# A change to a kernel

A Trainium2 kernel in Tile. Each change is traced through the code before it is run; then its result is given, and at the end why.

## The inputs

From the reference program:

~~~python
D_MODEL = 1024
BATCH = 1
SEQ = 256
DEPTH = 2
GRID_W = 64
CTX_LEN = 256
HEAD_DIM = 128
FNET_GROUPS = 4
FNET_GROUP_DIM = 64
FNET_WIDTH = FNET_GROUPS * FNET_GROUP_DIM
GQA_Q_HEADS = 6
GQA_KV_HEADS = 2
GQA_GROUP = GQA_Q_HEADS // GQA_KV_HEADS
AB_IN_WIDTH = FNET_WIDTH + (GQA_Q_HEADS + 2 * GQA_KV_HEADS) * HEAD_DIM
AB_OUT_WIDTH = FNET_WIDTH + GQA_Q_HEADS * HEAD_DIM
ROPE_THETA = 10000.0
Q_BLOCK = 128
NA_HEADS = 8
NA_WIDTH = NA_HEADS * HEAD_DIM
NA_KH = 8
NA_KW = 16
NA_ROWS_PER_BLOCK = Q_BLOCK // GRID_W
NEG_INF = -1e30
N_EXPERTS = 64
TOP_K = 8
EXPERT_DIM = 256
SHARED_DIM = 256
ROUTE_SCALE = 2.5
MOE_BLOCK = 128
DN_ALPHA = (2 * DEPTH) ** 0.25
DN_BETA = (8 * DEPTH) ** -0.25
N_EVEN = (DEPTH + 1) // 2
N_ODD = DEPTH // 2
LN_EPS = 1e-6
RMS_EPS = 1e-6
kernel_name = "hybrid_fourier_gqa_natten_moe_deepnorm"
_drawn_inputs = setup_inputs
def setup_inputs(seed: int = 0) -> dict:
    key = jax.random.key(seed)
    ks = iter(jax.random.split(key, 32))
    D = D_MODEL
    def nrm(shape, scale):
        return jax.random.normal(next(ks), shape, jnp.float32) * scale
    return {
        "x": nrm((BATCH, SEQ, D), 1.0),
        "c": nrm((BATCH, D), 1.0),
        "ctx": nrm((BATCH, CTX_LEN, D), 1.0),
        "c_ctx": nrm((D,), 1.0),
        "w_mod": nrm((DEPTH, D, 6 * D), 0.5 * D ** -0.5),
        "b_mod": nrm((DEPTH, 6 * D), 0.02),
        "ln1_g": 1.0 + nrm((DEPTH, D), 0.05),
        "ln1_b": nrm((DEPTH, D), 0.02),
        "ln2_g": 1.0 + nrm((DEPTH, D), 0.05),
        "ln2_b": nrm((DEPTH, D), 0.02),
        "ab_w_in": nrm((N_EVEN, D, AB_IN_WIDTH), D ** -0.5),
        "ab_w_fnet": nrm((N_EVEN, FNET_GROUPS, FNET_GROUP_DIM, FNET_GROUP_DIM), FNET_GROUP_DIM ** -0.5),
        "ab_q_norm": 1.0 + nrm((N_EVEN, HEAD_DIM), 0.05),
        "ab_k_norm": 1.0 + nrm((N_EVEN, HEAD_DIM), 0.05),
        "ab_w_out": nrm((N_EVEN, AB_OUT_WIDTH, D), AB_OUT_WIDTH ** -0.5 * DN_BETA),
        "na_w_in": nrm((N_ODD, D, 3 * NA_WIDTH), D ** -0.5),
        "na_rpb": nrm((N_ODD, NA_HEADS, 2 * NA_KH - 1, 2 * NA_KW - 1), 0.5),
        "na_w_out": nrm((N_ODD, NA_WIDTH, D), NA_WIDTH ** -0.5 * DN_BETA),
        "moe_w_router": nrm((DEPTH, D, N_EXPERTS), D ** -0.5),
        "moe_bias": nrm((DEPTH, N_EXPERTS), 0.01),
        "moe_w_gate": nrm((DEPTH, N_EXPERTS, D, EXPERT_DIM), D ** -0.5),
        "moe_w_up": nrm((DEPTH, N_EXPERTS, D, EXPERT_DIM), D ** -0.5),
        "moe_w_down": nrm((DEPTH, N_EXPERTS, EXPERT_DIM, D), EXPERT_DIM ** -0.5 * DN_BETA),
        "sh_w_gate": nrm((DEPTH, D, SHARED_DIM), D ** -0.5),
        "sh_w_up": nrm((DEPTH, D, SHARED_DIM), D ** -0.5),
        "sh_w_down": nrm((DEPTH, SHARED_DIM, D), SHARED_DIM ** -0.5 * DN_BETA),
    }
def setup_inputs(seed=0):
    import zlib
    import numpy as np
    out = dict(_drawn_inputs(seed))
    spreads = {}
    factors = {'ctx': 3.64, 'ab_q_norm': 8.0, 'ab_k_norm': 8.0, 'na_rpb': 8.0}
    for name, (base, spread) in spreads.items():
        noise = np.random.default_rng([zlib.crc32(name.encode()), seed]).standard_normal(out[name].shape)
        drawn = base * np.exp(spread * noise) if base else spread * noise
        out[name] = __import__('jax').numpy.asarray(drawn.astype(out[name].dtype))
    for name, factor in factors.items():
        out[name] = (out[name] * factor).astype(out[name].dtype)
    return out
~~~

## The kernel

This version passes the check below. Parts that the changes do not touch are left out, as marked.

~~~python
import math
from contextlib import ExitStack
from itertools import chain
import numpy as np
import concourse.bass as bass
import concourse.tile as tile
from concourse import mybir
from concourse.bass import ds
from concourse._compat import with_exitstack
F32 = mybir.dt.float32
F32R = mybir.dt.float32r
BF = mybir.dt.bfloat16
I32 = mybir.dt.int32
AF = mybir.ActivationFunctionType
OP = mybir.AluOpType
# ... lines 16 to 20 left out
HD = 128
NE = 64
NJ = 8
# ... lines 24 to 26 left out
SCALE = HD ** -0.5
# ... lines 28 to 32 left out
SG = 8
class Plan:
    def __init__(self, layer):
        self.rank, self.cap, self.jobs = [], [], []
        if layer == 0:
# ... lines 38 to 50 left out
            units = [["big"] * 6, ["trio"] * 11, ["pair"] * 8]
            n = [len(u) for u in units]
            done = [0, 0, 0]
# ... lines 54 to 91 left out
def tile_block(ctx: ExitStack, tc: tile.TileContext, I, out):
    nc = tc.nc
    V, A, G, T, S = nc.vector, nc.scalar, nc.gpsimd, nc.tensor, nc.sync
    const = ctx.enter_context(tc.tile_pool(name="const", bufs=1))
    wp = ctx.enter_context(tc.tile_pool(name="wp", bufs=1))
    keep = ctx.enter_context(tc.tile_pool(name="keep", bufs=1))
    pp = ctx.enter_context(tc.tile_pool(name="pp", bufs=8, space=PSUM))
    dp = ctx.enter_context(tc.tile_pool(name="dp", bufs=1, space=DRAM))
    def bank(dt=F32):
        return pp.tile([128, 512], dt, name="bank", tag="bank")
    def w16(shape, name="w16", dt=F32):
        return wp.tile(shape, dt, name=name, tag="w16", bufs=4)
    def w8(shape, name="w8"):
        return wp.tile(shape, F32, name=name, tag="w8", bufs=3)
    def k4(shape, name="k4", dt=F32):
        return keep.tile(shape, dt, name=name, tag="k4", bufs=NK4)
    def k2(shape, name="k2", dt=F32):
        return keep.tile(shape, dt, name=name, tag="k2", bufs=5)
    def t8(shape, name="t8", dt=F32R):
        return keep.tile(shape, dt, name=name, tag="t8", bufs=4)
# ... lines 112 to 115 left out
    def split(o_h, o_l, src, eng=V):
        A.copy(o_h, src)
        eng.tensor_sub(o_l, src, o_h.bitcast(F32))
    def mm3(p, xh, xl, wh, wl, first, last):
        T.matmul(p, xh, wh, start=first, stop=False)
        T.matmul(p, xl, wh, start=False, stop=False)
        T.matmul(p, xh, wl, start=False, stop=last)
    class Stream:
        def __init__(self, ahead):
            self.items, self.n_load, self.n_work, self.ahead = [], 0, 0, ahead
        def add(self, load, work):
            self.items.append([load, work, None])
        def tick(self, n=1):
            while n > 0:
                if self.n_work == len(self.items):
                    return
                n -= self.items[self.n_work][0] is not None
                while self.n_load < min(self.n_work + self.ahead, len(self.items)):
                    it_ = self.items[self.n_load]
                    it_[2] = it_[0] and it_[0]()
                    self.n_load += 1
                it_ = self.items[self.n_work]
                it_[1](it_[2])
                it_[2] = None
                self.n_work += 1
        def drain(self):
            self.tick(len(self.items))
    wm = [w16([128, NJ, 512])]
    S.dma_start(wm[0], I["w_mod"].rearrange("l (j p) n -> l p j n", p=128)[0, :, :, 0:512])
    ident = const.tile([128, 128], F32, name="ident")
# ... lines 146 to 158 left out
    G.iota(it, pattern=[[1, 512]], base=-int(FAR), channel_multiplier=0, allow_small_or_imprecise_dtypes=True)
    ib = const.tile([128, 160], BF, name="ib")
    G.iota(ib, pattern=[[1, 160]], base=1, channel_multiplier=0, allow_small_or_imprecise_dtypes=True)
    pid = const.tile([128, 1], F32, name="pid")
    G.iota(pid, pattern=[[1, 1]], base=0, channel_multiplier=1, allow_small_or_imprecise_dtypes=True)
    dif = k2([128, 128], "dif")
    G.iota(dif, pattern=[[1, 128]], base=0, channel_multiplier=-1, allow_small_or_imprecise_dtypes=True)
    ub = const.tile([128, 128], BF, name="ub")
    V.tensor_scalar(ub, dif, 0.0, None, op0=OP.is_gt)
# ... lines 168 to 189 left out
    mwt = I["w_mod"].rearrange("l (j p) n -> l p j n", p=128)
    acol, bcol = {}, {}
# ... lines 192 to 194 left out
    for l in range(2):
        raw.append(const.tile([128, 7, 2, NJ], F32, name=f"raw{l}"))
# ... lines 197 to 205 left out
        par.append(const.tile([128, 10, NJ], F32, name=f"par{l}"))
# ... lines 207 to 213 left out
    def mod_mm(p, w, js):
        for j in js:
            g = j % 4
            T.matmul(p[32 * g:32 * g + 32], scT[:, j, :], w[:, j - js[0], :], start=j < 4, stop=j >= 4,
                     tile_position=(0, 32 * g))
    pend_mod = []
    def mod_flush():
        for f in pend_mod:
            f()
        pend_mod.clear()
    def mod_columns(l, s, p):
        m = k2([128, 512], "mods")
        A.copy(m, p)
        def later():
            q = bank()
            for k in range(4):
                T.matmul(q[:, 2 * k:2 * k + 2], m[:, k * 128:k * 128 + 128], sel, start=True, stop=True)
            V.tensor_copy(raw[l][:, s // 2, :, (s % 2) * 4:(s % 2) * 4 + 4],
                          q[:, :8].rearrange("p (k s) -> p s k", s=2))
        pend_mod.append(later)
    def mod_affine(l):
        a = const.tile([128, 2, NJ], F32, name=f"acol{l}")
        b = const.tile([128, 2, NJ], F32, name=f"bcol{l}")
        both_ = lambda k: par[l][:, k, None, :].to_broadcast([128, 2, NJ])
        V.tensor_add(b, raw[l][:, 0], both_(0))
        V.tensor_add(a, raw[l][:, 1], both_(1))
        V.tensor_scalar(a, a, 1.0, None, op0=OP.add)
        if l:
            tb = const.tile([128, 2, NJ], F32, name=f"tb{l}")
            V.tensor_mul(tb, a, both_(9))
            V.tensor_add(b, b, tb)
            V.tensor_mul(a, a, both_(8))
        acol[l], bcol[l] = a, b
    def mod_rows(l):
        r = raw[l]
        both_ = lambda k: par[l][:, k, None, :].to_broadcast([128, 2, NJ])
        V.tensor_add(r[:, 2:6], r[:, 2:6], par[l][:, 2:6, None, :].to_broadcast([128, 4, 2, NJ]))
        V.scalar_tensor_tensor(r[:, 6], r[:, 4], 1.0, both_(7), op0=OP.add, op1=OP.mult)
        V.tensor_add(r[:, 3], r[:, 3], r[:, 6])
        V.scalar_tensor_tensor(r[:, 4], r[:, 4], 1.0, both_(6), op0=OP.add, op1=OP.mult)
        V.tensor_scalar(r[:, 6], par[l][:, 6:8], ALPHA, None, op0=OP.mult)
        def later():
            p = bank()
            T.transpose(p[:80, :128], r[:, 2:7].rearrange("p a s j -> p (a s j)"), ident)
            o = k2([128, 128], "rowo")
# ... lines 259 to 269 stand in the diff
                if h == 0:
                    stt["p"] = bank()
                mod_mm(stt["p"], w, range(4 * h, 4 * h + 4))
                mod_flush()
                if h == 1:
                    mod_columns(l, s, stt["p"])
# ... lines 276 to 284 stand in the diff
        st.add(None, last)
    def modrow(l, nm, s):
        o = MODROW[nm] + (8 * s if nm in ("g1", "B2", "A2", "g2") else 0)
        return rows(rowsd[l, o:o + 8].rearrange("j p -> (j p)"), 128)
    def make_hT(l):
        hh, hl = [[t8([128, 4, 512], "hT") for _ in range(2)] for _ in range(2)]
        ps = {}
        def turn(j):
            ps[j] = bank()
            for t in range(4):
                T.transpose(ps[j][:, t * 128:t * 128 + 128], xt[t][:, j * 128:j * 128 + 128], ident)
        def scale(j):
            p = ps.pop(j)
            f = k2([128, 512], "hTf")
            A.activation(f[:, :256], p[:, :256], AF.Identity, bias=bcol[l][:, 0, j:j + 1], scale=acol[l][:, 0, j:j + 1])
            V.tensor_scalar(f[:, 256:], p[:, 256:], acol[l][:, 1, j:j + 1], bcol[l][:, 1, j:j + 1],
# ... lines 301 to 306 stand in the diff
        V.tensor_scalar(v, v, 0.5, None, op0=OP.mult)
        for _ in range(3):
            V.tensor_mul(t, y, y)
            V.tensor_mul(t, t, v)
            V.scalar_tensor_tensor(y, t, 1.5, y, op0=OP.subtract, op1=OP.mult)
    class Stats:
        def __init__(self, pool, n, bufs=1):
            self.mv = pool.tile([128, n, 2], F32, name="mv", tag=f"mv{n}", bufs=bufs)
            self.rs = pool.tile([128, 3, n], F32, name="rs", tag=f"rs{n}", bufs=bufs)
            self.pool, self.n = pool, n
        def of(self, xs):
            for t, x in enumerate(xs):
                st = self.pool.tile([128, 2, 6], F32, name="st", tag="st", bufs=2)
                for k in range(2):
                    V.bn_stats(st[:, k], x[:, k * 512:k * 512 + 512])
                V.bn_aggr(self.mv[:, t], st.rearrange("p a b -> p (a b)"))
            V.tensor_scalar(self.rs[:, 1], self.mv[:, :, 1], EPS, None, op0=OP.add)
# ... lines 324 to 327 left out
    def softmax(p, nk, mixp, scale, bias=None):
        ps = k2([128, 512], "ps")
        if bias is not None:
            V.tensor_add(p[:, :256], p[:, :256], bias)
        mx = mixp.tile([128, 4], F32, name="mx", tag="mx", bufs=6)
        V.reduce_max(mx[:, 0:1], p[:, :nk], axis=AX.X)
        V.tensor_scalar(mx[:, 1:2], mx[:, 0:1], -scale, None, op0=OP.mult)
        A.activation(ps[:, :nk], p[:, :nk], AF.Exp, bias=mx[:, 1:2], scale=scale, accum_out=mx[:, 2:3])
        V.reciprocal(mx[:, 3:4], mx[:, 2:3])
        V.tensor_scalar(ps[:, :nk], ps[:, :nk], mx[:, 3:4], None, op0=OP.mult)
        return ps
    def transpose_P(ps, nk, PT, q0):
        n = nk // 128
        p = bank()
        for k in range(n):
            T.transpose(p[:, k * 128:k * 128 + 128], ps[:, k * 128:k * 128 + 128], ident)
        A.copy(PT[:, :n, q0:q0 + 128], p[:, :nk].rearrange("p (n q) -> p n q", q=128))
    def w_parts(shape, src, eng=V):
        wh, wl = k4(shape, "wh", F32R), k4(shape, "wl", F32R)
# ... lines 347 to 349 left out
    def prefetch(w, jj, eng=V):
        ready_parts[id(w), jj] = w_parts([128, 2, 512], w[:, jj:jj + 2, :], eng)
    def project(w, out_mm, tick, n=4, eng=V, nxt=None):
        ps = [bank() for _ in range(n)]
        for jj in range(0, NJ, 2):
            if (id(w), jj) not in ready_parts:
                prefetch(w, jj, eng)
            wh, wl = ready_parts.pop((id(w), jj))
            if nxt:
                if jj + 2 < NJ:
                    prefetch(w, jj + 2, eng)
                elif nxt() is not None:
                    prefetch(nxt(), 0, eng)
            for i in range(n):
                for j in range(2):
                    out_mm(ps[i], i, jj + j, wh[:, j], wl[:, j])
            tick()
        return ps
    def token_major(h):
        def f(p, i, j, wh, wl):
            sl = slice(i * 128, i * 128 + 128)
            mm3(p, h(0, j, sl), h(1, j, sl), wh, wl, j == 0, j == NJ - 1)
        return f
    def channel_major(h, n):
        def f(p, i, j, wh, wl):
            c = slice(i * 128, i * 128 + 128)
            xh, xl = h(0, j, slice(0, n)), h(1, j, slice(0, n))
            mm3(p[:, :n], wh[:, c], wl[:, c], xh, xl, j == 0, j == NJ - 1)
        return f
    def w_out_stream(st, wo, store):
        W = wo.rearrange("(j p) n -> p j n", p=128)
        def item(n, h):
            def load():
                w = w8([128, 4, 512])
                S.dma_start(w, W[:, 4 * h:4 * h + 4, n * 512:n * 512 + 512])
                return w
            def work(w):
                if h == 0:
                    store[n] = [w16([128, NJ, 512], "wo", F32R) for _ in range(2)]
                for q in range(2):
                    sl = slice(4 * h + 2 * q, 4 * h + 2 * q + 2)
                    split(store[n][0][:, sl], store[n][1][:, sl], w[:, 2 * q:2 * q + 2], G)
            return load, work
        for n in range(2):
            for h in range(2):
                st.add(*item(n, h))
    def mixer_ab(mp, st):
        W = I["ab_w_in"][0].rearrange("(j p) n -> p j n", p=128)
        ws = {}
        def load_w(n, k):
            if k == 0:
                ws[n] = w16([128, NJ, 512])
            S.dma_start(ws[n][:, 2 * k:2 * k + 2], W[:, 2 * k:2 * k + 2, n * 512:n * 512 + 512])
        for s in range(1, 4):
            wm.append(w16([128, NJ, 512]))
            S.dma_start(wm[s], mwt[0, :, :, s * 512:s * 512 + 512])
        xt.extend(load_x(t) for t in range(4))
        for k in range(4):
# ... lines 408 to 417 stand in the diff
        prefetch(ws[2], 0)
        for j in range(4):
            turn(j)
            scale(j)
        gn = mp.tile([128, 2, 128], F32, name="gn")
        for q, nm in enumerate(("ab_q_norm", "ab_k_norm")):
            ap = I[nm][0]
            G.dma_start(gn[:, q], bass.AP(tensor=ap.tensor, offset=ap.offset, ap=[[0, 128], [1, 128]]))
        cs = k2([128, 2, 2, 128], "cs")
        G.dma_start(cs, I["rope"].rearrange("(t p) k d -> p t k d", p=128))
        cg = k4([128, 2, 2, 2, 128], "cg")
        gsw = gn.rearrange("p q (h a i) -> p q h a i", h=2, a=2)
        for t in range(2):
            G.tensor_mul(cg[:, t, 0], gn, cs[:, t, 0:1].to_broadcast([128, 2, 128]))
            for q in range(2):
                d = cg[:, t, 1, q].rearrange("p (h a i) -> p h a i", h=2, a=2)
                c_ = cs[:, t, 1].rearrange("p (h a i) -> p h a i", h=2, a=2)
# ... lines 435 to 442 stand in the diff
        vf = [k4([128, 4, 256], "vf") for _ in range(2)]
        def heads(x, s, q, h0):
            n = 2
            x = x.rearrange("p t (h d) -> p t h d", d=128)
            t1, t2 = [k2([128, 2, n, 128], "tt") for _ in range(2)]
            rr = mp.tile([128, 3, 4], F32, name="rr", tag="rr", bufs=6)
            r0, r1, r2 = [rr[:, k, :2 * n] for k in range(3)]
            for t in range(2):
                for k in range(n):
                    A.activation(t1[:, t, k], x[:, t, k], AF.Square, accum_out=rr[:, 1, t * n + k:t * n + k + 1])
            V.tensor_scalar(r1, r1, 1.0 / HD, EPS, op0=OP.mult, op1=OP.add)
# ... lines 454 to 456 left out
            if s == 0:
                for t in range(2):
                    G.tensor_mul(t1[:, t], x[:, t], cg[:, t, 0, q][:, None, :].to_broadcast([128, n, 128]))
# ... lines 460 to 467 left out
            def later():
                p = bank()
                for i in range(2):
                    for t in range(2):
                        T.transpose(p[:, i * 256 + t * 128:i * 256 + t * 128 + 128], x[:, t, i], ident)
                A.copy(qkT[h0 // 2][:, :, s * 256:s * 256 + 256], p.rearrange("p (h q) -> p h q", h=2))
            return later
        def part(n, steps):
            steps = iter(steps)
            ps = project(ws[n], token_major(h), lambda: next(steps)(), nxt=lambda: ws.get(n - 1))
            c0, nh = ((256, 2), (0, 4), (0, 2))[n]
            pj = [k4([128, 2, 512], "pj") for _ in range(2)] if nh == 4 else k4([128, 4, 256], "pj")
            xs = pj if nh == 4 else [pj[:, 0:2], pj[:, 2:4]]
            for t in range(4):
                A.copy(xs[t // 2][:, t % 2], ps[t][:, c0:c0 + nh * 128])
                if n == 0:
                    A.copy(vf[0][:, t], ps[t][:, :256])
                elif n == 2:
                    A.copy(vf[1][:, t], ps[t][:, 256:])
            return [lambda k=k, o=o: heads(xs[k][:, :, o * 128:o * 128 + 256], k, int(n == 2), (0, 2, 6)[n] + o)
                    for k in range(2) for o in range(0, nh, 2)]
        def fourier_0():
# ... lines 490 to 495 left out
            for hf in range(2):
                A.activation(bd[64 * hf:64 * hf + 64, :, :, 64 * hf:64 * hf + 64],
                             p[64 * hf:64 * hf + 64, 0:256].rearrange("p (k g d) -> p k g d", k=2, g=2), AF.Copy,
                             scale=1.0 / 128.0)
# ... lines 500 to 512 left out
        PTs = {}
# ... lines 514 to 519 left out
        def attend(h, s, t, ps):
            n = 4 if s == 0 else 2
            if t == 0:
                PTs[0] = k4([128, 4, 256], "PT")
            PT = PTs[0]
            transpose_P(ps, n * 128, PT, t * 128)
            if t == 0:
                return
            def later():
                p = bank()
                for k in range(n):
                    T.matmul(p[:, :256], vf[1][:, 4 - n + k, (h // 3) * 128:(h // 3) * 128 + 128], PT[:, k, :],
                             start=k == 0, stop=k == n - 1)
                j, sl = 2 + h, slice(s * 256, s * 256 + 256)
                split(yh[j // 4][:, j % 4, sl], yl[j // 4][:, j % 4, sl], p[:, :256])
            return later
        units = [(h, s, t) for h in (2, 3, 4, 5, 0, 1) for s in range(2) for t in range(2)]
        def attention(extra):
            sms, late = {}, None
            for i in range(len(units) + 3):
                if i < len(units):
                    sms[i] = score(*units[i])
                for f in extra.get(i, ()):
                    f()
                if i >= 2 and i % 3 != 1:
                    st.tick()
                if late:
                    late()
                late = None
                if 2 <= i < len(units) + 2:
                    late = attend(*units[i - 2], sms.pop(i - 2))
                yield
        def steps(*fs):
# ... lines 553 to 557 left out
        def hT(*js):
            return [f for j in js for f in (lambda: turn(j), lambda: scale(j))]
        def loads(n):
            return [[lambda k=k: load_w(n, k)] for k in range(4)]
        def pre(fs, k, out):
            return lambda: out.append(fs[k]())
# ... lines 564 to 566 left out
        lk = part(2, steps(hT(4) + hT(5) + l1[0], hT(6) + hT(7) + l1[1], l1[2], l1[3]))
        xt.clear()
        l0 = loads(0)
        lq = part(1, steps(l0[0] + [pre(lk, 0, o1)], [run(o1, 0), pre(lk, 1, o1)] + l0[1], [run(o1, 1)] + l0[2], l0[3]))
        yh, yl = [[t8([128, 4, 512], "yT") for _ in range(2)] for _ in range(2)]
        lq[0], lq[1] = (lambda f: lambda: o2.append(f()))(lq[0]), lq[1]
        lq[0]()
        ex = {}
        att = attention(ex)
        lq0 = part(0, steps([pre(lq, 1, o2), run(o2, 0), pre(lq, 2, o2)], [run(o2, 1), run(o2, 2), pre(lq, 3, o2)],
                            [run(o2, 3), lambda: next(att)], [lambda: next(att)]))
        o3.append(lq0[0]())
        o3.append(lq0[1]())
        fc = k4([128, 1024], "fc")
        dft = fc[:, 0:1024].rearrange("p (t n) -> p t n", t=2)
        cw = k4([128, 1024], "cw")
        cd = cw[:64, 0:128].rearrange("p (k b) -> p k b", k=2)
        wf = cw[:64, 128:384].rearrange("p (g b) -> p g b", g=4)
        bd = cw[:, 512:1024].rearrange("p (k g n) -> p k g n", k=2, g=2)
        S.dma_start(dft, I["dft"].rearrange("(t p) n -> p t n", p=128))
        G.dma_start(cd, I["dftc"].rearrange("k a b -> a k b"))
        G.dma_start(wf, I["ab_w_fnet"][0].rearrange("g a b -> a g b"))
        G.memset(bd, 0.0)
        ex.update({4: [o3[0], fourier_0], 6: [o3[1]], 8: [lambda: fourier_a(0)], 10: [lambda: fourier_b(0)],
                   12: [lambda: fourier_a(1)], 14: [lambda: fourier_b(1)]})
        for k in range(4):
            ex.setdefault(4 * k + 3, []).append(wos.tick)
# ... lines 594 to 692 stand in the diff
        if l == 0:
            xt.append(load_x(t))
        x = xt[t]
        for n in range(2):
            sl = slice(n * 512, n * 512 + 512)
            tmp = k2([128, 512], "tmp")
            V.tensor_mul(tmp, ps[n], g1[:, sl])
            V.scalar_tensor_tensor(x[:, sl], x[:, sl], ALPHA, tmp, op0=OP.mult, op1=OP.add)
        mu, rs = Stats(mp, 1, 2).of([x])[0]
        h2 = k4([128, D], "h2")
        V.scalar_tensor_tensor(h2, x, mu, A2, op0=OP.subtract, op1=OP.mult)
        hp = k4([128, NJ, 128], "hp")
        V.scalar_tensor_tensor(hp.rearrange("t j p -> t p j"), h2.rearrange("t (p j) -> t p j", j=NJ), rs,
                               B2.rearrange("t (p j) -> t p j", j=NJ), op0=OP.mult, op1=OP.add)
        nm = mp.tile([128, 1], F32, name="nm", tag="nm", bufs=2)
        V.tensor_scalar(nm, mu, rs, -1.0, op0=OP.mult, op1=OP.mult)
        A.activation(x, x, AF.Identity, bias=nm, scale=rs)
        G.tensor_mul(x, x, lg)
        G.tensor_add(x, x, lb)
        S.dma_start(h2d[t * 128:t * 128 + 128, :], hp.rearrange("t j p -> t (j p)"))
        if l == 0:
            S.dma_start(xd[t * 128:t * 128 + 128, :], x)
        return hp
    def transpose_h2(hp):
        hT = k4([128, NJ, 128], "h2T")
        for q in range(2):
            p = bank()
            for j in range(4):
                T.transpose(p[:, j * 128:j * 128 + 128], hp[:, q * 4 + j], ident)
            A.copy(hT[:, q * 4:q * 4 + 4], p.rearrange("p (j q) -> p j q", j=4))
# ... lines 723 to 729 stand in the diff
        def load_gu(g_ap, u_ap):
            w = w16([128, 2, NJ, FF])
            S.dma_start(w[:, 0], g_ap.rearrange("o (p j) n -> p (o j) n", j=NJ))
            S.dma_start(w[:, 1], u_ap.rearrange("o (p j) n -> p (o j) n", j=NJ))
            return w
        def load_dn(d_ap, tile=w8):
            w = tile([128, 2, D])
            S.dma_start(w, d_ap.rearrange("o (p j) n -> p (o j) n", j=2))
            return w
        def expert(c):
            e = ds(S.value_load(ordi[0:1, c:c + 1], min_val=0, max_val=NE - 1), 1)
# ... lines 741 to 743 left out
        S.dma_start(cst, I[f"cols{l}"])
        jm = mp.tile([128, NJOB[l], 3], F32, name="jm")
        S.dma_start(jm, I[f"jmask{l}"])
        rw = k2([128, NJ, NE], "rw")
        S.dma_start(rw, I["moe_w_router"][l].rearrange("(p j) n -> p j n", j=NJ))
        rb = mp.tile([128, NE], F32, name="rb")
        S.dma_start(rb, bass.AP(tensor=I["moe_bias"].tensor, offset=I["moe_bias"][l].offset, ap=[[0, 128], [1, NE]]))
        sh = []
        for nm in ("sh_w_gate", "sh_w_up"):
            w = w8([128, NJ, FF])
            S.dma_start(w, I[nm][l].rearrange("(p j) n -> p j n", j=NJ))
            sh.append(w)
        shared = [[lambda j: sh[0][:, j, :], lambda j: sh[1][:, j, :]], load_dn(I["sh_w_down"][l:l + 1])]
        M = mp.tile([128, nt, NE], BF, name="M")
        wT = k2([64, 4, 128], "wT")
        h2T = []
        def route(t, hp):
            h2T.append(transpose_h2(hp))
            if l:
                h2p[t] = [k4([128, NJ, 128], "h2p", F32R) for _ in range(2)]
                A.copy(h2p[t][0], hp)
                G.tensor_sub(h2p[t][1], hp, h2p[t][0].bitcast(F32))
# ... lines 766 to 858 left out
        def slots(j0, j1):
# ... lines 860 to 880 left out
            sl = mp.tile([128, SG, 5], F32, name="sl", tag="sl", bufs=1)
# ... lines 882 to 891 left out
        def act_T(a, passes):
# ... lines 893 to 900 left out
            hl = [mp.tile([128, 2, 128], F32R, name="aT" + n, tag="k1", bufs=4) for n in "hl"]
# ... lines 902 to 966 left out
        after = []
# ... lines 968 to 1032 left out
        add = {0: lambda t, r, p: V.tensor_add(acc[t][:, r], acc[t][:, r], p)}
# ... lines 1034 to 1048 left out
        def overflow():
# ... lines 1050 to 1054 left out
            for t in range(nt):
                T.matmul(p[:NE, 0:1], OV[:, t], onesb[:, 0:1], start=t == 0, stop=t == nt - 1)
# ... lines 1057 to 1064 left out
            V.tensor_scalar(rk[:, 4:5], p[:NE, 0:1], -FAR, None, op0=OP.add)
            V.tensor_sub(rk[:, 5:6], rk[:, 4:5], rk[:, 3:4])
            V.tensor_copy(nbk, p[0:1, 1:2])
            ind = k2([64, 2, MAXB], "ind")
# ... lines 1069 to 1078 left out
            V.tensor_scalar(nbase, it[:, :MAXB], FAR, None, op0=OP.add)
            V.tensor_sub(nbase, nbase, p[:, 128:128 + MAXB])
            V.tensor_scalar(nbase, nbase, 128.0, None, op0=OP.mult)
            yield
        passes = [3 if l == 0 and len(sg_) == 1 else 4 for sg_ in jobs]
        grp, sc = [], iter(())
        n_piece = -(-2 * nt // GRP)
        over = overflow()
        LA = 3 if l == 0 else 2
        with tc.manual_schedule(engines={mybir.EngineType.SP, mybir.EngineType.PE}):
            hps, h2p = {}, {}
            rw_ = {}
            lgb = [modrow(l, nm, 0) for nm in ("lg", "lb")]
# ... lines 1092 to 1098 stand in the diff
                    route_T(t - 2)
                hps[t] = norm_h2(l, t, ps, rw_, mp)
            have = {}
            for c in range(NS):
                w = load_gu(I["moe_w_gate"][l, c:c + 1], I["moe_w_up"][l, c:c + 1])
                have[c] = [[lambda j, w=w: w[:, :, j, :]],
                           load_dn(I["moe_w_down"][l, c:c + 1], lambda shape: t8(shape, "dn", F32)), w]
            shs = [shared_expert(t) for t in range(nt)]
            def sh_step(*ts):
                for t in ts:
                    next(shs[t], None)
# ... lines 1110 to 1112 left out
            def slots_until(j):
                while ready[0] < min(j, njob):
                    next(more)
            xs = {}
            if l == 0:
                sh_step(0, 1, 0)
                route(3, hps.pop(3))
                route_T(2)
                sh_step(1, 0, 2)
                next(rank)
# ... lines 1123 to 1126 left out
                next(rank)
                sh_step(3)
                next(rank)
                sh_step(2)
                tr = slots_T(xgs[0], passes[0])
                xs[0] = next(tr)
                for _ in tr:
                    pass
                next(rank)
# ... lines 1136 to 1150 left out
            for j in range(njob):
# ... lines 1152 to 1163 left out
                ws = [have[sg_[0]] for sg_ in segs]
# ... lines 1165 to 1176 left out
                if l:
                    next(rank, None)
                    if j == 1:
                        gm = gather_mm(2)
                        both(xs, 2, next(gm))
                        next(gm)
                    next(gm, None)
                else:
                    if j + 2 < njob:
                        gather(xgs[j % 2], idx[:, j + 2:j + 3])
                    if j + 1 < njob:
                        tr = slots_T(xgs[(j + 1) % 2], passes[j + 1])
                        xs[j + 1] = next(tr)
                        next(tr)
                for _ in range(n_piece // 2):
                    next(sc, None)
                aT = act_T(a, passes[j])
                if l == 0:
                    next(tr, None)
                if l == 0 and j == 0:
                    sh_step(3)
                for _ in range(n_piece - n_piece // 2):
                    next(sc, None)
                ps = down3(aT, ws[0]) if passes[j] == 3 else down(aT, ws, segs)
                if j == 0:
                    for _ in rank:
                        pass
                next(more, None)
                next(more, None)
                slots_until(j + 1 + LA)
                if j >= n0 + 2:
                    next(over, None)
                grp.append(place(ps, tok[:, j:j + 1]))
                if len(grp) == GRP or j >= njob - 2:
                    for _ in sc:
                        pass
                    sc, grp = scatter(grp), []
# ... lines 1214 to 1219 stand in the diff
            V.tensor_copy(ecol, blk[:, :, ds(i, 1)].rearrange("a b c -> a (b c)"))
            e = ds(S.value_load(ecol[:, 0:1], min_val=0, max_val=NE - 1), 1)
            r = ds(V.value_load(ecol[:, 1:2], min_val=0, max_val=NE - 1), 1)
            wg = load_gu(I["moe_w_gate"][l, e], I["moe_w_up"][l, e])
            w = [[lambda j: wg[:, :, j, :]], load_dn(I["moe_w_down"][l, e])]
            pc = mp.tile([128, nt], F32, name="pc", tag="pc")
            V.tensor_scalar(pc, opos[:, :, r].rearrange("p t o -> p (t o)"), nbase[:, ds(i, 1)], None,
                            op0=OP.subtract)
            wc = mp.tile([128, nt, 5], BF, name="wc", tag="wc")
            V.tensor_copy(wc, wt[:, :, r, :].rearrange("p t o k -> p t (o k)"))
            p = bank()
            for t in range(nt):
                oh = mp.tile([128, 128], BF, name="oh", tag="oh", bufs=2 * nt)
                V.tensor_scalar(oh, ib[:, :128], pc[:, t:t + 1], None, op0=OP.is_equal)
                T.matmul(p[:, :5], oh, wc[:, t, :], start=t == 0, stop=t == nt - 1)
# ... lines 1235 to 1240 left out
            x1 = k4([128, D], "x1")
# ... lines 1242 to 1244 left out
            xT = next(tr)
            for _ in tr:
                pass
            p = gate_up(xT, [w], [0])
            for _ in scatter([place(down(act_mul(p, w1, 4), [w], [0]), t1)]):
# ... lines 1250 to 1252 left out
    def finish0(pairs):
        for t in range(4):
            mu, rs = pairs[t // 2][t % 2]
            V.tensor_scalar(xt[t], xt[t], mu, rs, op0=OP.subtract, op1=OP.mult)
    def ln2_affine0():
        lg, lb = rows(I["ln2_g"][0], 128), rows(I["ln2_b"][0], 128)
        for t in range(2):
            G.tensor_mul(xt[t], xt[t], lg)
            G.tensor_add(xt[t], xt[t], lb)
    def finish1(st, lg, lb):
        for t in range(2):
            mu, rs = st[t]
            V.scalar_tensor_tensor(xt[t], xt[t], mu, lg, op0=OP.subtract, op1=OP.mult)
            V.scalar_tensor_tensor(xt[t], xt[t], rs, lb, op0=OP.mult, op1=OP.add)
            S.dma_start(out[0, t * 128:t * 128 + 128, :], xt[t])
    st = Stream(3)
    xt = []
    mix0 = ExitStack()
    mp = mix0.enter_context(tc.tile_pool(name="mix0", bufs=1))
    with tc.manual_schedule(engines={mybir.EngineType.SP, mybir.EngineType.PE}):
# ... lines 1273 to 1279 stand in the diff
            for n in range(2):
                mm3(ps[n], yT(0, j, sl), yT(1, j, sl), wo[n][0][:, j], wo[n][1][:, j], j == 0, j == NJ - 1)
# ... lines 1282 to 1291 stand in the diff
def _shape_constants():
    c = {"ident": np.eye(128, dtype=np.float32)}
    sel = np.zeros((128, 2), np.float32)
    sel[0::32, 0] = 1.0
    sel[1::32, 1] = 1.0
    c["sel"] = sel
    for l, pl in enumerate(PLANS):
        cols = np.zeros((128, 2, NE), np.float32)
# ... lines 1300 to 1303 left out
        for j, segs in enumerate(pl.jobs):
            c0 = min(s[0] for s in segs)
            for col, lane, n, _ in segs:
# ... lines 1307 to 1342 left out
def kernel(**inputs):
# ... lines 1344 to 1349 left out
    arrays, I = {}, {}
    for n, a in host.items():
        arrays[f"in_{n}_dram"] = a
        I[n] = nc.dram_tensor(f"in_{n}_dram", a.shape, mybir.dt.from_np(a.dtype), kind="ExternalInput").ap()
# ... lines 1354 to 1358 left out
~~~

## The check

Each version is built for the chip and then run in the instruction-level simulator with its race detector on. The run must end, and the outputs must be finite and agree with the reference within bounds. A version can fail by a data race, a semaphore race, a deadlock, NaN or inf, wrong values, a read of memory that it has not written, or a refusal by the build. The simulator fills memory that was never written with NaN and refuses most reads of bytes that still belong to an earlier tile. Tile gives a tile its slot at its first write; tiles of one tag take their slots in the order in which the code first writes them, while other ready work may be reordered; a deadlock over slots is found when the kernel is built.

## Change 1, to the kernel above

~~~diff
--- before.py
+++ after.py
@@ -259,11 +259,16 @@
             A.copy(o[:80], p[:80, :128])
             G.dma_start(rowsd[l], o[:80])
         pend_mod.append(later)
-    def mod_stream(st, l, slices):
+    def mod_slice(l, s, w):
+        p = bank()
+        mod_mm(p, w, range(NJ))
+        mod_flush()
+        mod_columns(l, s, p)
+    def mod_stream(st, l, slices, done, alloc=w8):
         stt = {}
         def item(s, h):
             def load():
-                w = w8([128, 4, 512])
+                w = alloc([128, 4, 512])
                 S.dma_start(w, mwt[l, :, 4 * h:4 * h + 4, s * 512:s * 512 + 512])
                 return w
             def work(w):
@@ -276,9 +281,7 @@
             return load, work
         def last(w):
             mod_flush()
-            if l:
-                mod_affine(l)
-            mod_rows(l)
+            done(l)
         for s in slices:
             for h in range(2):
                 st.add(*item(s, h))
@@ -301,6 +304,23 @@
                             op0=OP.mult, op1=OP.add)
             split(hh[j // 4][:, j % 4], hl[j // 4][:, j % 4], f)
         return turn, scale, lambda q, j, sl: (hh, hl)[q][j // 4][:, j % 4, sl]
+    def make_hT1():
+        hh, hl = [[t8([128, 4, 512], "hT") for _ in range(2)] for _ in range(2)]
+        def turn(s, jj):
+            p = bank()
+            for k in range(2):
+                for t in range(2):
+                    j = 2 * jj + k
+                    T.transpose(p[:, k * 256 + t * 128:k * 256 + t * 128 + 128], xt[2 * s + t][:, j * 128:j * 128 + 128],
+                                ident)
+            f = k2([128, 2, 256], "hTf")
+            j = 2 * jj
+            A.activation(f[:, 0], p[:, :256], AF.Identity, bias=bcol[1][:, s, j:j + 1], scale=acol[1][:, s, j:j + 1])
+            V.tensor_scalar(f[:, 1], p[:, 256:], acol[1][:, s, j + 1:j + 2], bcol[1][:, s, j + 1:j + 2],
+                            op0=OP.mult, op1=OP.add)
+            d = [q[jj // 2][:, jj % 2 * 2:jj % 2 * 2 + 2, s * 256:s * 256 + 256] for q in (hh, hl)]
+            split(d[0], d[1], f)
+        return turn, lambda q, j, sl: (hh, hl)[q][j // 4][:, j % 4, sl]
     def rsqrt(y, v, t):
         V.tensor_scalar(t.bitcast(I32), v.bitcast(I32), 1, None, op0=OP.arith_shift_right)
         V.tensor_scalar(y.bitcast(I32), t.bitcast(I32), -1.0, float(0x5f3759df - 2 ** 31), op0=OP.mult, op1=OP.add)
@@ -408,10 +428,7 @@
             load_w(2, k)
         turn, scale, h = make_hT(0)
         for s in range(4):
-            p = bank()
-            mod_mm(p, wm[s], range(NJ))
-            mod_flush()
-            mod_columns(0, s, p)
+            mod_slice(0, s, wm[s])
         par_columns()
         mod_flush()
         mod_affine(0)
@@ -435,8 +452,8 @@
                 for a in range(2):
                     G.tensor_mul(d[:, :, a], gsw[:, q, :, 1 - a], c_[:, :, a])
         wo = {}
-        mod_stream(st, 0, range(4, 12))
-        mod_stream(st, 1, range(12))
+        mod_stream(st, 0, range(4, 12), mod_rows)
+        mod_stream(st, 1, range(4), mod_affine)
         wos = Stream(1)
         w_out_stream(wos, I["ab_w_out"][0], wo)
         qkT = [k4([128, 2, 512], "qkT") for _ in range(4)]
@@ -594,99 +611,137 @@
         for _ in att:
             pass
         return (lambda q, j, sl: (yh, yl)[q][j // 4][:, j % 4, sl]), wo
-    na_load = {}
+    na = {}
     def preload_na():
         W = I["na_w_in"][0].rearrange("(j p) n -> p j n", p=128)
         def load(c):
             w = w16([128, NJ, 512])
             S.dma_start(w, W[:, :, c * 512:c * 512 + 512])
             return w
-        na_load["load"] = load
-        na_load[0] = [load(2), load(0), load(4)]
+        na["load"] = load
+        m = [w16([128, NJ, 512]), w8([128, 4, 512]), w8([128, 4, 512])]
+        S.dma_start(m[0], mwt[1, :, :, 2048:2560])
+        for h in range(2):
+            S.dma_start(m[1 + h], mwt[1, :, 4 * h:4 * h + 4, 2560:3072])
+        na[0], na[2] = load(0), load(2)
+        na["mod"] = m
+    def mods_na():
+        m = na.pop("mod")
+        mod_slice(1, 4, m[0])
+        p = bank()
+        for h in range(2):
+            mod_mm(p, m[1 + h], range(4 * h, 4 * h + 4))
+        mod_flush()
+        mod_columns(1, 5, p)
+        mod_flush()
     def mixer_na(mp):
-        ws, bt = na_load, []
-        load = na_load.pop("load")
+        load = na.pop("load")
+        na[4], na[1] = load(4), load(1)
+        st = Stream(2)
+        mod_stream(st, 1, range(6, 12), mod_rows,
+                   lambda shape: mp.tile(shape, F32, name="mh", tag="mh", bufs=2))
+        bt = []
         for t in range(2):
             b = w8([128, 8, 256], name="bias")
             S.dma_start(b, I["na_bias"][t])
             bt.append(b)
-        turn, scale, h = make_hT(1)
-        for j in range(NJ):
-            turn(j)
-            scale(j)
+        turn, h = make_hT1()
         yT = [k4([128, 4, 256], "yT") for _ in range(2)]
         kv, qT = {}, {}
-        def fill(n, tick):
+        def fill(n, steps):
+            steps = iter(steps)
+            tick = lambda: next(steps)()
+            qT[n] = k4([128, 4, 256], "qT")
+            ps = project(na[n], channel_major(h, 256), tick, nxt=lambda: na[2 + n])
+            del na[n]
+            for i in range(4):
+                A.activation(qT[n][:, i], ps[i][:, :256], AF.Copy, scale=SCALE)
             kv[n] = w16([128, 8, 512], "kv")
-            qT[n] = k4([128, 4, 256], "qT")
-            wk, wq, wv = ws.pop(n)
-            ps = project(wk, channel_major(h, 512), tick, eng=V if n else G)
+            ps = project(na[2 + n], channel_major(h, 512), tick, nxt=lambda: na[4 + n])
+            del na[2 + n]
             for i in range(4):
                 A.copy(kv[n][:, i], ps[i])
             if n == 0:
-                ws[1] = [load(3)]
-            ps = project(wq, channel_major(h, 256), tick)
-            for i in range(4):
-                A.activation(qT[n][:, i], ps[i][:, :256], AF.Copy, scale=SCALE)
-            if n == 0:
-                ws[1].append(load(1))
-            ps = project(wv, token_major(h), tick)
+                na[3] = load(3)
+            ps = project(na[4 + n], token_major(h), tick, nxt=lambda: na.get(1))
+            del na[4 + n]
             for i in range(4):
                 A.copy(kv[n][:, 4 + i], ps[i])
             if n == 0:
-                ws[1].append(load(5))
-        PTs = {}
+                na[5] = load(5)
+        pools = [mp]
         def score(n, hh, t):
             p = bank()
             T.matmul(p, qT[n][:, hh, t * 128:t * 128 + 128], kv[n][:, hh], start=True, stop=True)
-            return softmax(p, 512, mp, 1.0, bt[t][:, n * 4 + hh])
+            return softmax(p, 512, pools[-1], 1.0, bt[t][:, n * 4 + hh])
         def attend(n, hh, t, ps):
-            if t == 0:
-                PTs[0] = k4([128, 4, 256], "PT")
-            PT = PTs[0]
-            transpose_P(ps, 512, PT, t * 128)
-            if t == 0:
-                return
-            p = bank()
-            for k in range(4):
-                T.matmul(p[:, :256], kv[n][:, 4 + k, hh * 128:hh * 128 + 128], PT[:, k, :], start=k == 0, stop=k == 3)
-            A.copy(yT[n][:, hh], p[:, :256])
-        def attention(n):
-            units = [(n, hh, t) for hh in range(4) for t in range(2)]
-            sms = {}
-            for i in range(len(units) + 2):
+            PT = k4([128, 4, 128], "PT")
+            transpose_P(ps, 512, PT, 0)
+            def later():
+                p = bank()
+                for k in range(4):
+                    T.matmul(p[:, :128], kv[n][:, 4 + k, hh * 128:hh * 128 + 128], PT[:, k, :], start=k == 0,
+                             stop=k == 3)
+                A.copy(yT[n][:, hh, t * 128:t * 128 + 128], p[:, :128])
+            return later
+        def attention(units):
+            sms, late = {}, None
+            for i in range(len(units) + 3):
                 if i < len(units):
                     sms[i] = score(*units[i])
-                if i >= 2:
-                    attend(*units[i - 2], sms.pop(i - 2))
+                if late:
+                    late()
+                late = None
+                if 2 <= i < len(units) + 2:
+                    late = attend(*units[i - 2], sms.pop(i - 2))
                 yield
-        fill(0, lambda: None)
-        g = attention(0)
-        fill(1, lambda: next(g, None))
+        for jj in range(2):
+            turn(0, jj)
+        g = attention([(0, hh, t) for hh in range(4) for t in range(2)])
+        def turns(*a):
+            for s, jj in a:
+                turn(s, jj)
+        tail = lambda: next(g, None)
+        fill(0, [lambda: turns((0, 2), (1, 0)), lambda: turns((0, 3), (1, 1)), lambda: turns((1, 2)),
+                 lambda: turns((1, 3))] + [st.tick] * 8)
+        del xt[2:]
+        def both_():
+            st.tick()
+            tail()
+        fill(1, [both_] * 4 + [tail] * 8)
         for _ in g:
             pass
+        del kv[0], qT[0]
+        st.drain()
+        mod_flush()
         wo = []
         for n in range(2):
             w = w16([128, NJ, 512])
             S.dma_start(w, I["na_w_out"][0].rearrange("(j p) n -> p j n", p=128)[:, :, n * 512:n * 512 + 512])
             wo.append(w)
-        pend = []
+        pos_ = {t: [None, None] for t in range(2)}
         def part(t, n, j):
+            if j == 0:
+                pos_[t][n] = bank()
             T.matmul(pos_[t][n], yT[j // 4][:, j % 4, t * 128:t * 128 + 128], wo[n][:, j, :], start=j == 0,
                      stop=j == NJ - 1)
-        pos_ = [[bank(), bank()] for _ in range(2)]
-        todo = [(t, n, j) for t in range(2) for n in range(2) for j in range(4)]
-        for _ in attention(1):
-            for _ in range(2):
-                if todo:
-                    part(*todo.pop(0))
-        for a_ in todo:
-            part(*a_)
-        def out_of(t):
-            for n in range(2):
-                for j in range(4, 8):
-                    part(t, n, j)
-            return pos_[t]
+        g1 = attention([(1, hh, t) for t in range(2) for hh in range(4)])
+        def out_of(t, mp):
+            pools.append(mp)
+            if t == 0:
+                todo = ([[(0, n, j) for j in (2 * k, 2 * k + 1)] for n in range(2) for k in range(2)]
+                        + [[(0, 0, 4), (0, 1, 4)], [(0, 0, 5), (0, 1, 5)], [(0, 0, 6), (0, 1, 6)], [(0, 0, 7), (0, 1, 7)]])
+            else:
+                todo = ([[(1, n, j) for j in range(4)] for n in range(2)]
+                        + [[(1, n, 4 + k) for n in range(2)] for k in range(4)])
+            for a_ in todo:
+                next(g1, None)
+                for b_ in a_:
+                    part(*b_)
+            if t:
+                for c_ in (kv, qT, bt, yT, wo):
+                    c_.clear()
+            return pos_.pop(t)
         return out_of
     def norm_h2(l, t, ps, rw_, mp):
         g1, A2, B2, lg, lb = rw_
@@ -723,7 +778,7 @@
         return hT
     h2d = dp.tile([512, D], F32, name="h2d")
     xd = dp.tile([512, D], F32, name="xd")
-    def moe(l, out_of, nt, mp, pre=lambda: None):
+    def moe(l, out_of, nt, mp, pre=lambda: None, post=lambda: None):
         n2 = nt * 128
         pl = PLANS[l]
         NS = pl.ahead
@@ -1092,7 +1147,7 @@
             for t in range(nt):
                 if t % 2 == 0:
                     rw_ = [modrow(l, nm, t // 2) for nm in ("g1", "A2", "B2")] + lgb
-                ps = out_of(t)
+                ps = out_of(t, mp)
                 if t:
                     route(t - 1, hps.pop(t - 1))
                 if t > 1:
@@ -1214,6 +1269,7 @@
             for _ in sc:
                 pass
             all_stats()
+            post()
         n_blk = nc.values_load(nbk[0:1, 0:1], min_val=0, max_val=MAXB)
         with tc.For_i(0, n_blk) as i:
             ecol = mp.tile([1, 2], I32, name="ecol", tag="ecol")
@@ -1273,7 +1329,7 @@
         yT, wo = mixer_ab(mp, st)
         st.drain()
         mod_flush()
-    def out0(t):
+    def out0(t, mp):
         ps = [bank(), bank()]
         sl = slice(t * 128, t * 128 + 128)
         for j in range(NJ):
@@ -1282,10 +1338,11 @@
         return ps
     mix0.close()
     with tc.tile_pool(name="moe0", bufs=1) as mp:
-        finish0(moe(0, out0, 4, mp, preload_na)[0])
+        finish0(moe(0, out0, 4, mp, preload_na, mods_na)[0])
     with tc.tile_pool(name="mix1", bufs=1) as mp:
-        out1 = mixer_na(mp)
-        ln2_affine0()
+        with tc.manual_schedule(engines={mybir.EngineType.SP, mybir.EngineType.PE}):
+            out1 = mixer_na(mp)
+            ln2_affine0()
     with tc.tile_pool(name="moe1", bufs=1) as mp:
         pairs, lgb = moe(1, out1, 2, mp)
         finish1(pairs[0], *lgb)
~~~

### Trace

1. Hunks in order.
- `mod_slice` factored out; `mod_stream` takes `done` and `alloc`.
- `last` calls `done(l)`.
- New `make_hT1`: four t8 tiles, one bank and one k2 tile per `turn(s, jj)`.
- `mixer_ab` calls `mod_slice`; layer 1 streams slices 0-3 only, ending in `mod_affine`.
- `preload_na` loads slice 4 (w16), slice 5 (two w8), `na[0]`, `na[2]` (w16); new `mods_na`.
- `mixer_na`: `na[4]`, `na[1]`, stream of slices 6-11 on tag "mh" (bufs=2), reordered `fill`, per-unit `PT`, attention of group 1 moved into `out_of`.
- `moe` gains `post`, passes `mp` to `out_of`.
- `mixer_na` now sits under `manual_schedule` for SP and PE.

2. Modulation data. `mod_columns` writes `raw[l][:, s // 2]`: slices 0-3 give rows 0-1, which is all `mod_affine` reads. Slice 4 is columns 2048:2560 and slice 5 is 2560:3072, matching the DMAs; both fill row 2 in `mods_na`. Slices 6-11 fill rows 3-5. `last` flushes, runs `mod_rows(1)`, and `mod_flush()` after `st.drain()` writes `rowsd[1]` before `moe(1)` calls `modrow`. In `mods_na`, h=0 has `start=j < 4` on four quadrants and h=1 accumulates, as the four `tile_position` groups require.

3. Stream ticks. 12 items plus `last`; `fill(0)` gives 8 ticks, `fill(1)` 4, `drain` the rest. With `ahead` 2 and bufs=2, tick k loads item k+1 into the slot of item k-1, whose matmuls were traced a tick earlier. Each `fill` consumes 3×4 = 12 steps; both lists hold 4+8.

4. hT coverage. `turn(0,0)`, `turn(0,1)` give j 0-3, columns 0:256. The q projection reads `slice(0, 256)`: jj=0 reads j 0,1; its tick writes j 4,5; jj=2's tick writes j 6,7; both precede their reads. Columns 256:512 are complete after tick four, before the 512-wide k projection. For jj=3, `q[1][:, 2:4]` is j 6,7, agreeing with `h`'s `j // 4`, `j % 4`. Weights: chunks 0,1 are q, 2,3 k, 4,5 v, the same mapping as the old `[load(2), load(0), load(4)]` to wk, wq, wv.

5. Is there a PSUM collision in `turn`? ScalarE reads `p[:, :256]`, VectorE `p[:, 256:]` of one bank. The Trainium skill, "PSUM — Partial Sum Buffer", warns that two engines reading one bank collide even on disjoint columns. Both reads are of one pool tile `p`, and Tile serializes two engines on the same bank within a tensor, which orders them.

6. w16 slots (4). After `preload_na`: m0, na0, na2 live, one slot for expert weights until the call; its position in `moe` is left out. `mods_na` releases m0 before the `For_i`, leaving two slots for `load_gu` there; w8 is released likewise for `load_dn`. In `mixer_na`: na0, na2, na4, na1 fill four. kv0 takes na0's slot (`del na[n]`, last read by the jj=6 prefetch). na3 takes na2's; na5 takes na4's. Live: na1, kv0, na3, na5. kv1 takes na1's slot after the q projection. wo0, wo1 take two of na3, na5, kv0. No allocation waits on a later reader.

7. SP order. na4, na1, bt0, bt1, mh0, mh1, then na3, which waits for the k projection's splits, traced earlier. na5 waits for the v splits. The later mh loads follow them and are read by later ticks. `wo` waits only on `fill(1)`. Program order on SP closes no cycle.

8. `ready_parts` keys. `nxt` prefetches `na[2+n]`, `na[4+n]`, `na.get(1)`; each entry is popped while its tile is still in `na`. At n=1 `na[1]` is deleted, `get` returns None. `na[3]` and `na[5]` exist from `fill(0)`. A stale `id` cannot be matched.

9. PSUM (8 banks) in `fill(1)` with `both_`: 4 projection banks, `stt["p"]` held across a tick, one score, one transpose, one attend or `q`. Score banks are drained by ScalarE/VectorE work depending only on earlier instructions, so transients release; the long-lived count is 5. In `out_of(0)`: 2 held; `out_of(1)`: 2 more, the first pair released by `norm_h2(0)`.

10. k2 (5 slots). Held across steps: `sms` keeps two `ps`, three at a score. `mods` is held one tick until `mod_flush`: four. After `out_of(0)`: g1 has run i=0..7; units 6 and 7 are scored, two `ps` pending, one `PT` pending. `rw` (k2) lives through routing; `wT` is first written in routing. `norm_h2(0)` then needs `tmp`: ps6, ps7, rw, tmp is four of five, each `tmp` released by the next VectorE op. `route(0)` follows `out_of(1)`, by which the `ps` are consumed.

11. `part` timing. g1 order is t outer: unit u=hh for t=0; `attend` at i=u+2, `later` at i=u+3. j=4 (hh=0) is written at i=3 and read in todo entry 4, after i=4. j=7 is written at i=6, read after i=7. For t=1: entries 0,1 run i=8,9 reading `yT[0]`; j=4 is unit 4 (i=7); j=5 unit 5 (i=8); j=6 unit 6 (i=9); j=7 unit 7 (i=10, entry 2), read in entry 5. Every read follows its write. Each `pos_` group has its own bank and starts at j=0.

12. `mx` pool. `pools[-1]` is evaluated in `score`; g1 first advances after `pools.append(mp)`, so the closed mix1 pool is never used.

13. k4 pressure. Live at `norm_h2(0)`: `qT[1]` is done after unit 7's score, xt×2, yT×2, PT, the row tiles of `modrow`, `h2`, `hp`; `ln2_affine0` rows are released by GpSimd. In `fill(1)`: xt×2, qT0, qT1, yT0, PT, four weight parts with look-ahead: ten, plus a second PT transiently. The old code held xt×2, qT0, qT1, yT0, PT and two parts. `NK4` and the tag of `rows` are left out.

14. Space. mix1 gains "mh": 2 × 4×512×4 = 16 KiB, previously about 200 B of `mx`. mix1 closes before moe1, whose pool already holds `wt`, `M`, `jm`, k1 tiles; the total cannot be formed. moe1 gains six small `mx` slots. w8: bt0, bt1 live to the last score while the shared weights want three slots; `sh[1]`'s DMA waits for bt release. `bt[0]` is last read at i=3, `bt[1]` at i=7. These DMAs are traced before the manual block, ahead of the `modrow` DMAs; the scores depend on no such DMA, so the wait resolves.

15. `xt`. `del xt[2:]` follows all turns; `ln2_affine0` writes xt0, xt1 after the transposes read them, a WAR Tile tracks.

16. Weighing. No certain fault appears in the printed lines. The open risks are the 16 KiB "mh" tag and k4 depth, both build-time and dependent on unseen constants. The riskiest access is `part` reading `yT[1]` for hh=3, closed by entry `[(0, 0, 7), (0, 1, 7)]` coming after i=6's `late()`. The forecast is a pass.

Verdict before the run: it passes the check (chance of passing: 66 in 100).

### Result

The version passed the check.

## Why change 1 passed

A near version deadlocked:

~~~text
DeadlockException: Deadlock detected!
Tile ss_8843 (needed by I-8738, BassTileLoopBlock from kernel.py::1273) is waiting for a slot of tag 'k2' of pool 'keep' (bufs=5); only 1 of that tag's slots is held (by mods_8721), but this control-flow block can't start until as many are free as its body uses.
If the tiles on a line above must be live at the same time, raise bufs= for their tag or give some of them another tag.
  line 1411, in kernel: with tile.TileContext(nc) as tc:
~~~

From that version to this one:

~~~diff
--- before.py
+++ after.py
@@ -634,4 +634,5 @@
         mod_flush()
         mod_columns(1, 5, p)
+        mod_flush()
     def mixer_na(mp):
         load = na.pop("load")
~~~

The fragile place is the end of the new `mods_na`, which `moe` runs as `post()` just before `tc.For_i(0, n_blk)`. `mod_columns(1, 5, p)` writes the k2 tile `mods` with `A.copy(m, p)` but only appends its reader `later` to `pend_mod`. The final `mod_flush()` traces those matmuls at once, so the tile is released ahead of the loop.

Without that line the next printed `mod_flush()` is in the `work` of the first `st.tick` in `mixer_na`, after the loop, so `mods` holds one of the five k2 slots across it. The message says exactly that: the loop block I-8738 waits for a slot of tag 'k2' (bufs=5) for ss_8843, one slot is held by mods_8721, and the block cannot start until as many are free as its body uses. That rule comes from the message. The body's k2 allocations are left out, but if four free slots are too few it likely uses all five. The holder's reader stands behind the loop, which closes the cycle at build time.

In the earlier kernel every `mods` tile was flushed before `moe`, by the next `mod_flush()` in the slice code, by the one after `par_columns()`, or by `last`. A chip run of this version: not run.

The trace in hindsight. The forecast was right, but the closing `mod_flush()` of `mods_na` was never named. Step 6 checked only w16 and w8 across the `For_i`; step 10 counted k2 only in layer 1.

The counts in steps 6 and 10 stand as far as the printed lines show: three w16 tiles of four leave one, and `wT` is unwritten at `norm_h2(0)`, so ps6, ps7, `rw` and `tmp` are four of five. Step 7 is false at "mh0, mh1, then na3" and at "The later mh loads follow them": the k projection of `fill(0)` runs four stream ticks, so mh0 to mh4 are loaded before `na[3] = load(3)`, and mh5 to mh8 before `na[5] = load(5)`. Its conclusion stands, since mh0 and mh1 take the tag's two unused slots and each later one of these loads waits on matmuls of an earlier tick.

Steps 13 and 14 rested on left-out `NK4`, `rows` and pool totals; the pass settles k4 depth and the 16 KiB "mh" tag for the build.

To carry over. When code that defers a tile's reader to a pending list is moved in front of a `tc.For_i`, check that the list is flushed before the loop, and count every tag the loop body shares: as the message for k2 puts it, the block can't start until as many are free as its body uses.
